# A change to a kernel

A Trainium2 kernel in raw Bass. Each change is traced through the code before it is run; then its result is given, and at the end why.

## The inputs

From the reference program:

~~~python
D_MODEL = 1024
BATCH = 1
SEQ = 256
DEPTH = 1
D_MIX = D_MODEL
GLA_HEADS = 4
GLA_DV = (D_MIX // 2) // GLA_HEADS
GLA_DK = GLA_DV // 2
GLA_LOWRANK = 16
GLA_TAU = 16.0
GLA_CHUNK = 16
ATT_HEADS = 8
ATT_HD = (D_MIX - GLA_HEADS * GLA_DV) // ATT_HEADS
DILATIONS = ((128, 1), (512, 4), (2048, 16))
ATT_BLOCK = 128
N_GROUPS = 4
EXPERTS_PER_GROUP = 8
N_EXPERTS = N_GROUPS * EXPERTS_PER_GROUP
TOP_K = 2
D_FF_EXPERT = 512
MOE_BLOCK = 128
EPS = 1e-6
GLA_QK = GLA_HEADS * GLA_DK
GLA_V = GLA_HEADS * GLA_DV
ATT_W = ATT_HEADS * ATT_HD
IN_SIZES = (GLA_QK, GLA_QK, GLA_V, GLA_V, GLA_LOWRANK, ATT_W, ATT_W, ATT_W)
IN_SPLITS = tuple(sum(IN_SIZES[:i + 1]) for i in range(len(IN_SIZES) - 1))
IN_COLS = sum(IN_SIZES)
CTX_LEN = 256
GRID_W = 64
CHUNK = 64
HG_DK = 128
HG_HEADS = D_MODEL // HG_DK
HG_DV = D_MODEL // HG_HEADS
HG_FDIM = HG_HEADS * HG_DK
HG_VDIM = HG_HEADS * HG_DV
ML_HEADS = 4
ML_DV = D_MODEL // ML_HEADS
ML_DK = ML_DV // 2
ML_QKDIM = ML_HEADS * ML_DK
def setup_inputs(seed=0):
    out = dict(first_inputs(seed))
    for name, value in second_inputs(seed + 1).items():
        if name != "x":
            out[name + "_2"] = value
    return out
def setup_inputs(seed=0):
    import zlib
    import numpy as np
    out = dict(_drawn_inputs(seed))
    spreads = {}
    factors = {'router_group_b': 6.566,
     'router_expert_b': 3.429,
     'ctx_2': 2.771,
     'b_ada_2': 2.693,
     'norm1_g_2': 8.0,
     'norm2_g_2': 11.787,
     'hg_lb_logits_2': 6.852,
     'hg_norm_g_2': 8.0,
     'ml_conv_b_2': 64.0,
     'ml_norm_g_2': 44.694,
     'b_group_2': 20.003,
     'b_router_2': 46.504,
     'final_norm_g_2': 7.995,
     'ml_conv_w_2': 6.702}
    for name, (base, spread) in spreads.items():
        noise = np.random.default_rng([zlib.crc32(name.encode()), seed]).standard_normal(out[name].shape)
        drawn = base * np.exp(spread * noise) if base else spread * noise
        out[name] = jnp.asarray(drawn.astype(out[name].dtype))
    for name, factor in factors.items():
        out[name] = (out[name] * factor).astype(out[name].dtype)
    return out
~~~

## The kernel

This version passes the check below. Parts that the changes do not touch are left out, as marked.

~~~python
from contextlib import ExitStack, contextmanager
import concourse.bass as bass
from concourse import mybir
ALU = mybir.AluOpType
ACT = mybir.ActivationFunctionType
AX_X = mybir.AxisListType.X
F32 = mybir.dt.float32
I32 = mybir.dt.int32
U8 = mybir.dt.uint8
P = 128
D = 1024
T = 256
TT = T // P
# ... lines 14 to 17 left out
GH, GDK, GDV, GLR = 4, 64, 128, 16
AH, AHD = 8, 64
HH, HDK, HDV = 8, 128, 128
MH, MDK, MDV = 4, 128, 256
# ... lines 22 to 30 left out
        self.sem, self.n = sem, 0
# ... lines 32 to 43 left out
        def sem(name):
            sems.append(nc.alloc_semaphore(tag + name))
            return sems[-1]
# ... lines 47 to 69 left out
    c.ps = stack.enter_context(nc.psum_tensor("ps", [P, 8, BANK], F32))
# ... lines 71 to 82 left out
    c.S = c.states[:, 0:2 * D].rearrange("p (d n) -> p d n", d=2)
# ... lines 84 to 91 left out
def both_ways(eng, dst, src, sem):
    nonc = dict(allow_slow_non_contiguous=True)
    eng.dma_start(dst[:, 0, :], by_col(src), **nonc).then_inc(sem, 16)
    eng.dma_start(dst[:, 1, :], src.rearrange("o (p k) -> p (o k)", k=KD), **nonc).then_inc(sem, 16)
# ... lines 96 to 116 left out
def load_one(c, sp, sems, u, which, W, e=None, third=None):
    e = bass.ds(u, 1) if e is None else e
# ... lines 119 to 123 left out
    dst = c.ring[:, slot, :] if u < 2 else third[:, which, :]
    sp.dma_start(dst.rearrange("p (o n) -> p o n", o=1), src).then_inc(sems[slot], 16)
# ... lines 126 to 130 left out
def keep_busy(c, pe, bank, n):
    for _ in range(n):
        pe.matmul(c.ps[:, bank, 0:P], c.ident[:], c.ident[:], start=True, stop=True, skip_group_check=True)
# ... lines 134 to 136 left out
def mixer1(c, t, mod):
    nc, ps, h = c.nc, c.ps, c.h
    with phase(nc, "m1_") as (st, sb, sem):
# ... lines 140 to 143 left out
        sq = sb("sq", [P, D])
        gcol = sb("gcol", [P, KD])
        stat = sb("stat", [P, 2, 16])
# ... lines 147 to 186 left out
        hjunk = (gv[:].rearrange("p t n -> p (t n)"), sq)
# ... lines 188 to 200 left out
        s_sq, s_stat, s_rstd, s_n = sem("squares"), sem("stat"), sem("rstd"), sem("normed")
# ... lines 202 to 269 left out
        def _(pool):
# ... lines 271 to 282 left out
            pool.tensor_tensor(stat[:, 1, 0:TT], stat[:, 0, 0:TT], c.neg_half[:, 0:TT], ALU.pow).then_inc(s_rstd, 1)
# ... lines 284 to 300 left out
            pool.tensor_tensor(stat[:, 1, 0:8], stat[:, 0, 0:8], c.neg_half[:, 0:8], ALU.pow).then_inc(s_orstd, 1)
# ... lines 302 to 317 left out
        def _(pe):
            pe.wait_ge(s_ident, 1)
            keep_busy(c, pe, 4, 30)
# ... lines 321 to 326 left out
            def project(j, ks=range(KD)):
# ... lines 328 to 338 left out
                else:
                    if kind == "lr":
                        pe.wait_ge(s_lrw, 96)
                    for k in ks:
                        if j == 0 and k % 2 == 0:
                            pe.wait_ge((s_nTa, s_nTd)[(k // 2) % 2], k // 4 + 1)
                        first, end = k == 0, k == KD - 1
                        if kind == "T":
                            last = pe.matmul(ps[:, bank, 0:T], w[:, k, i * P:(i + 1) * P], nT[:, k, :], start=first, stop=end)
                        elif kind == "N":
                            last = pe.matmul(ps[:, bank, :], nT[:, k, i * P:(i + 1) * P], w[:, k, :], start=first, stop=end)
# ... lines 350 to 530 left out
            keep_busy(c, pe, 7, 4)
        @block.scalar
        def _(act):
# ... lines 534 to 539 left out
            act.activation(junk, h[:, 1, :], ACT.Square, accum_out=stat[:, 0, 1:2]).then_inc(s_sq, 1)
            act.wait_ge(s_rstd, 1)
            act.activation(n[:, 1, :], h[:, 1, :], ACT.Copy, scale=stat[:, 1, 1:2]).then_inc(s_n, 1)
            act.wait_ge(s_gain, 16)
            for b in (0, 2):
                act.wait_ge(s_tr, b + 1)
                for k in (2 * b, 2 * b + 1):
                    ins = act.activation(nT[:, k, :], ps[:, b, (k % 2) * T:(k % 2 + 1) * T], ACT.Copy, scale=gcol[:, k:k + 1])
# ... lines 548 to 554 left out
            def take(j):
# ... lines 556 to 558 left out
                if kind == "T":
                    dst = (aqT, akT)[x][:, i, :] if x < 2 else (qT, kT)[i // 2][:, i % 2, :]
                    scale = GDK ** -0.5 if x == 2 and i < 2 else 1.0
                    ins = act.activation(dst, ps[:, bank, 0:T], ACT.Copy, scale=scale)
                elif kind == "N":
                    dst = {3: gr, 4: gv, 5: av}[x][:, i, :]
                    ins = act.activation(dst, ps[:, bank, :], ACT.Silu if x == 3 else ACT.Copy)
                elif kind == "lr":
                    ins = act.activation(lrT[:], ps[:, bank, 0:T], ACT.Copy)
# ... lines 568 to 570 left out
            def exps(it):
                s = (S0[:], S1)[it]
                act.wait_ge(s_sub, it + 1)
                act.activation(s, s, ACT.Exp, scale=AHD ** -0.5).then_inc(s_exp, 1)
            def level(l):
# ... lines 576 to 578 left out
                act.activation(d[:, :, 0, :], d[:, :, 0, :], ACT.Exp, scale=-1.0 / 16).then_inc(s_E, 1)
                act.activation(d[:, :, 1, :], d[:, :, 1, :], ACT.Exp, scale=1.0 / 16).then_inc(s_E, 1)
# ... lines 581 to 592 left out
            link(act.activation(az[:], az[:], ACT.Exp, scale=-1.0))
            act.activation(az[:], az[:], ACT.Ln, bias=1.0).then_inc(s_ln, 1)
            take(16)
            for g, (it, jt, half) in enumerate(PT_GROUPS):
                act.wait_ge(s_PT, g + 1)
                hs = slice(half * 4, half * 4 + 4)
                dst = PT1[:, hs, :] if jt else PT0[:, hs, it * P:(it + 1) * P]
                act.activation(dst, ps[:, g % 4, :].rearrange("p (a n) -> p a n", a=4), ACT.Copy).then_inc(s_PTe, 1)
# ... lines 601 to 604 left out
            act.activation(mpart[:], ps[:, 7, :], ACT.Copy).then_inc(s_mptk, 1)
# ... lines 606 to 614 left out
            for b in range(2):
                act.wait_ge(s_pv, b + 1)
                act.activation(catA[:, 2 * b:2 * b + 2, :].rearrange("p k n -> p (k n)"), ps[:, 4 + b, :], ACT.Copy).then_inc(s_pvtk, 1)
            act.wait_ge(s_msum, 1)
            for r in range(2):
                ins = act.activation(c.modc[:, r, :].rearrange("p (i q) -> p q i", q=4),
                                     ps[:, 6, 0:4 * KD].rearrange("p (q i r) -> p q i r", q=4, r=2)[:, :, :, r], ACT.Copy)
# ... lines 622 to 629 left out
            for tt in range(TT):
                act.wait_ge(s_ctr, tt + 1)
                act.activation(catG[:, :, tt * P:(tt + 1) * P], ps[:, 2 + tt, :].rearrange("p (k n) -> p k n", k=4), ACT.Copy).then_inc(s_cT, 1)
            act.wait_ge(s_crs, 2)
            for tt in range(TT):
                act.activation(xc[:, tt, :], xc[:, tt, :], ACT.Copy, scale=hstat[:, 1, 6 + tt:7 + tt]).then_inc(s_cxn, 1)
# ... lines 636 to 640 left out
            def take_hT(g):
# ... lines 642 to 644 left out
                act.activation(hT[:, 4 * half:4 * half + ks, tile * P:(tile + 1) * P], ps[:, g, 0:ks * P].rearrange("p (k n) -> p k n", k=ks),
                               ACT.Copy).then_inc(s_hca, 1)
# ... lines 647 to 655 left out
        def _(dve):
# ... lines 657 to 661 left out
            dve.tensor_tensor_reduce(sq[:], h[:, 0, :], h[:, 0, :], 1.0, 0.0, ALU.mult, ALU.add, stat[:, 0, 0:1]).then_inc(s_sq, 1)
            dve.wait_ge(s_sq, 2)
            dve.tensor_scalar(stat[:, 0, 0:TT], stat[:, 0, 0:TT], 1.0 / D, EPS, ALU.mult, ALU.add).then_inc(s_stat, 1)
            dve.wait_ge(s_rstd, 1)
            dve.tensor_scalar(n[:, 0, :], h[:, 0, :], stat[:, 1, 0:1], None, ALU.mult).then_inc(s_n, 1)
# ... lines 667 to 678 left out
            for tt in range(TT):
                dd = (dist, part)[tt]
                ct, mt, tmp = cnt[:, tt, :], add[:, tt, :], sq[:, 0:T]
                m4, m16 = sq[:, 512:768].bitcast(I32), sq[:, 768:1024].bitcast(I32)
# ... lines 683 to 770 left out
            for i2 in range(TT):
                dve.wait_ge(s_og, i2 + 1)
                link(dve.tensor_copy(n[:, i2, 0:512], ps[:, i2, :]))
                link(dve.tensor_tensor(sq[:, 0:512], n[:, i2, 0:512], n[:, i2, 0:512], ALU.mult))
                link(dve.tensor_reduce(stat[:, 0, i2 * 4:i2 * 4 + 4], sq[:, 0:512].rearrange("p (a n) -> p a n", a=4), AX_X, ALU.add))
            dve.tensor_scalar(stat[:, 0, 0:8], stat[:, 0, 0:8], 1.0 / GDV, EPS, ALU.mult, ALU.add).then_inc(s_ostat, 1)
            dve.wait_ge(s_orstd, 1)
            dve.wait_ge(s_gn, 16)
            for i2 in range(TT):
                o = n[:, i2, 0:512].rearrange("p (a n) -> p a n", a=4)
                link(dve.tensor_tensor(o, o, stat[:, 1, i2 * 4:i2 * 4 + 4][:, :, None].to_broadcast([P, 4, P]), ALU.mult))
# ... lines 782 to 796 left out
def context(c, t, sb, sem, nT, sq, wide):
    ps = c.ps
# ... lines 799 to 829 left out
    V = big[:].rearrange("p (t d) -> p t d", t=TT)
# ... lines 831 to 836 left out
    XW = T + 2
# ... lines 838 to 841 left out
    K = (two(sq[:, 0:512]), two(kwF[:, 2 * XW:2 * XW + 512]))
    kdT = tuple(ap.rearrange("p (x t n) -> p x t n", x=2, t=TT) for ap in (sq[:, 512:1024], kwF[:, 2 * XW + 512:2 * XW + 1024]))
    Kc = (two(sq[:, 0:512]), two(big[:, 5 * T:7 * T]))
    sg = two(sq[:, 512:1024])
# ... lines 846 to 861 left out
    def sp_half(sp, v):
        g, second = unit(v)
        a = cols[g - 2]
        sp.dma_start(half[:, second, :].rearrange("p (k n) -> p k n", k=KD // 2),
                     t["w_in_2"][0, second * 512:second * 512 + 512, a:a + 512].rearrange("(k p) n -> p k n", p=P)).then_inc(s_w[second], 16)
        if g in ROWED and not second:
            sp.dma_start(brow2, t["b_in_2"][:, a:a + 512]).then_inc(s_row, 16)
    def sp_step(sp, i):
        for v in range(2, HALVES):
            if STEP[v - 2] + 2 == i:
                g, second = unit(v - 2)
                if second:
# ... lines 874 to 888 left out
    def act_rows(act):
        act.wait_ge(s_gm, 2)
        for b in range(4):
            act.wait_ge(s_xt, b + 1)
            for k in (2 * b, 2 * b + 1):
                ins = act.activation(nT[:, k, :], ps[:, b, (k % 2) * T:(k % 2 + 1) * T], ACT.Identity,
                                     scale=mcol[:, 0, k:k + 1], bias=c.modc[:, 1, k:k + 1])
            ins.then_inc(s_n, 1)
    def act_gates(act):
# ... lines 898 to 901 left out
        act.activation(LI, ps[0:MH, 6, :].rearrange("p (d n) -> p d n", d=2), ACT.Copy).then_inc(s_rows, 1)
        act.activation(LF, ps[0:MH, 7, :].rearrange("p (d n) -> p d n", d=2), ACT.Copy).then_inc(s_rows, 1)
# ... lines 904 to 963 left out
    def pe_main(pe, i):
# ... lines 965 to 969 left out
        g, second = unit(v)
# ... lines 971 to 980 left out
        w = half[:, second, :].rearrange("p (k n) -> p k n", k=KD // 2)
        if not second:
# ... lines 983 to 986 left out
        for b in (6, 7):
            if g in ROWED:
                for k in range(KD // 2):
                    k8 = 4 * second + k
                    mm = pe.matmul(ps[:, b, :], nT[:, k8, (b - 6) * P:(b - 5) * P], w[:, k, :], start=(k8 == 0), stop=(k8 == KD - 1),
                                   skip_group_check=True)
                if not second:
                    mm = pe.matmul(ps[:, b, :], c.ones[0:1, :], brow2, start=False, stop=False, skip_group_check=True)
            else:
                for j in range(2):
                    for k in range(KD // 2):
                        k8, at = 4 * second + k, (2 * (b - 6) + j) * P
                        mm = pe.matmul(ps[:, b, j * T:(j + 1) * T], w[:, k, at:at + P], nT[:, k8, :], start=(k8 == 0 and j == 0), stop=(k8 == KD - 1),
                                       skip_group_check=True)
            if second:
                mm.then_inc(s_fill[b], 1)
        if not second:
            mm.then_inc(s_first, 1)
    def act_early(act, i, last=False):
        if i == 2:
            act.wait_ge(s_az, 1)
            c.ach(act, act.activation(az, az, ACT.Exp, scale=-1.0))
# ... lines 1009 to 1015 left out
        for what, g, r in late if last else early[i]:
            a = units[g][1]
            if what == "hf_tr":
                act.wait_ge(s_fill[6 + r], nth[what, g, r, 6 + r])
                act.activation(kdT[r].rearrange("p x t n -> p (x t n)"), ps[:, 6 + r, :], ACT.Copy).then_inc(s_take[6 + r], 1)
            elif what == "C":
                for d in range(2):
                    act.wait_ge(s_fill[6 + d], nth[what, g, r, 6 + d])
                    act.activation(c.C[:, d, 2 * a + r, :], ps[:, 6 + d, 0:VW], ACT.Copy).then_inc(s_take[6 + d], 1)
            elif what == "states":
                d, h0 = a // 2, 4 * (a % 2) + 2 * r
                act.wait_ge(s_fill[6 + r], nth[what, g, r, 6 + r])
                act.activation(c.S[:, d, h0 * P:(h0 + 2) * P], ps[:, 6 + r, 0:2 * P], ACT.Copy).then_inc(s_take[6 + r], 1)
# ... lines 1029 to 1032 left out
    def act_main(act, i):
# ... lines 1034 to 1037 left out
        g, second = unit(at_step[i])
        kind, a = units[g]
        if not second:
# ... lines 1041 to 1046 left out
        for j in range(2):
# ... lines 1048 to 1051 left out
            elif kind == "mv":
                ins = act.activation(Vm[:, :, j, 0:MDV], two(ps[:, b, :]), ACT.Copy)
            elif kind == "hv":
                ins = act.activation(V[:, j, 512 * a:512 * a + 512], ps[:, b, :], ACT.Copy)
            else:
                d, h0 = a // 2, 4 * (a % 2) + 2 * j
                for h2 in range(2):
                    src = ps[:, b, h2 * T:(h2 + 1) * T]
                    act.activation(Fb[j][:, h2, 1:T + 1], src, ACT.Sigmoid, bias=c.bias2[:, 1 + d, h0 + h2:h0 + h2 + 1])
                    ins = act.activation(K[j][:, h2, :], src, ACT.Sigmoid, scale=-1.0, bias=nbF[:, d, h0 + h2:h0 + h2 + 1])
# ... lines 1062 to 1066 left out
    def dve_step(dve, i):
# ... lines 1068 to 1113 left out
        if i in at_step and unit(at_step[i])[1] and units[unit(at_step[i])[0]][0] in ("mk", "hf"):
# ... lines 1115 to 1118 left out
            if kind == "mk":
                for j in range(2):
                    ch = 2 * a + j
                    src, dst = Xc[:, j * XW:j * XW + T + 4], Kc[g][:, j, :]
                    link(dve.tensor_scalar(dst, src[:, 0:T], cw[:, 0, ch:ch + 1], cb[:, ch:ch + 1], ALU.mult, ALU.add))
                    for w in range(1, CONV_W):
                        ins = dve.scalar_tensor_tensor(dst, src[:, w:w + T], cw[:, w, ch:ch + 1], dst, ALU.mult, ALU.add)
# ... lines 1126 to 1149 left out
def moe(c, t, w, last):
    nc, ps, h = c.nc, c.ps, c.h
    with phase(nc, w["tag"]) as (st, sb, sem):
# ... lines 1153 to 1158 left out
        if mod is not None:
            gate_m = sb("gate_m", [P, 256])
        frow = sb("final_row", [P, D])
        n = sb("n", [P, TT, D])
        third = c.three if SETS == 3 else None
        if SETS == 3:
            nT, sq = third[:, 1, 0:KD * T].rearrange("p (k n) -> p k n", k=KD), third[:, 0, 0:D]
        else:
            nT = sb("nT", [P, KD, T])
            sq = sb("sq", [P, D])
        stat = sb("stat", [P, 2, 4])
# ... lines 1170 to 1185 left out
        both = sb("both", [P, TT, NE])
# ... lines 1187 to 1214 left out
        y = sb("y", [P, 256])
        x = context(c, t, sb, sem, nT, sq, wide) if "context" in w else None
        s_router, s_frow, s_gm = sem("router_in"), sem("final_row_in"), sem("gate_in")
        s_first, s_uph, s_tot = [sem(f"first_half_in{j}") for j in range(2)], sem("half_up_done"), sem("totals_done")
        s_sq, s_stat, s_rstd, s_n = sem("squares"), sem("stat"), sem("rstd"), sem("normed")
        s_tr, s_nTa, s_nTd, s_lg, s_lgtk = sem("tr"), sem("nT_even"), sem("nT_odd"), sem("lg_done"), sem("lg_taken")
        s_gd, s_ge, s_vd, s_ve, s_iota, s_ie = (sem(x) for x in ("gdiff", "gexp", "vdiff", "vexp", "iota", "iota_experts"))
        s_hot, s_pos, s_slot, s_rows, s_rtk = (sem(x) for x in ("hot", "pos_done", "slots", "rows_done", "rows_taken"))
        s_table = sem("block_table")
        sems = w["sems"]
        s_w1, s_w3, s_w2 = sems[0:3 * SETS:3], sems[1:3 * SETS:3], sems[2:3 * SETS:3] + sems[3 * SETS:]
        s_half = [sem(f"second_half_in{j}") for j in range(4)]
        downs = [c.ring[:, 2, :], c.ring[:, 5, :]] + ([third[:, 2, :]] if SETS == 3 else []) + [c.states[:, 0:KD * FF]]
        ONCE = SETS == 2
        DOWNS = len(downs) - ONCE
        LEAD = DOWNS - SETS
        ROTATE = (0, 1, 2, 0, 1, 2) if ONCE else ()
        down_at = lambda i: ROTATE[i] if i < len(ROTATE) else i % DOWNS
        next_down = lambda i: next((j for j in range(i + 1, STATIC) if down_at(j) == down_at(i)), None)
        down_nth = lambda i: sum(down_at(j) == down_at(i) for j in range(i + 1))
        down_uses = lambda u: sum(down_at(j) == u for j in range(STATIC))
        s_up, s_gather, s_comb, s_xm, s_down = (sem(x) for x in (
            "up_done", "gather_done", "combine_done", "x_scaled", "down_done"))
        s_silu, s_xg, s_y = sem("silu_done"), sem("x_transposed"), sem("y_taken")
        s_g, s_gT, s_Gt, s_xT, s_Gw = (sem(x) for x in ("g_ready", "gT_ready", "Gt_ready", "xT_ready", "Gw_ready"))
# ... lines 1240 to 1245 stand in the diff
        def count(eng):
            eng.wait_ge(s_table, 1)
            return eng.value_load(npair_i[0:1, 0:1], min_val=1, max_val=(MAXBLK - STATIC) // 2)
        block = st.enter_context(nc.Block())
        @block.sync
        def _(sp):
            def load_down(i):
                e = bass.ds(i, 1)
                sp.dma_start(downs[down_at(i)].rearrange("p (o n) -> p o n", o=1),
                             W[2][0, e].rearrange("o (p k) f -> p o (k f)", k=KF)).then_inc(s_w2[down_at(i)], 16)
            def load_expert(i):
                u, e, done = i % SETS, bass.ds(i, 1), i - SETS + 1
                if done == 1:
                    for half in range(2):
                        sp.wait_ge((s_uph, s_up)[half], 1)
                        cs = slice(half * KD * FF // 2, (half + 1) * KD * FF // 2)
                        for which in range(2):
                            sp.dma_start(c.ring[:, which, cs].rearrange("p (o n) -> p o n", o=1),
                                         W[which][0, e].rearrange("o (p k) f -> p o (k f)", k=KD)[:, :, cs]).then_inc((s_first, sems)[half][which], 16)
                else:
                    sp.wait_ge(s_up, done)
                    load_one(c, sp, sems, u, 0, W, e, third)
                    load_one(c, sp, sems, u, 1, W, e, third)
                later = next_down(i - SETS)
                if later is not None:
# ... lines 1271 to 1274 left out
            if mod is not None:
                for m in range(4):
                    at = 5 * D + m * 256
                    sp.dma_start(gate_m[32 * m:32 * m + 32, :], row_view(mod, at, at + 256, 32)).then_inc(s_gm, 16)
            sp.dma_start(frow[:], t[w["fg"]].rearrange("(o d) -> o d", o=1).to_broadcast([P, D])).then_inc(s_frow, 16)
            for i in range(SETS, STATIC):
                load_expert(i)
                if x is not None:
                    x.sp_step(sp, i)
            def load_last(u, e, done):
                sp.wait_ge(s_up, done)
                for half in range(2):
                    cs = slice(half * KD * FF // 2, (half + 1) * KD * FF // 2)
                    for which in range(2):
                        sp.dma_start(c.ring[:, 3 * u + which, cs].rearrange("p (o n) -> p o n", o=1),
                                     W[which][0, e].rearrange("o (p k) f -> p o (k f)", k=KD)[:, :, cs]).then_inc((sems[3 * u + which], s_half[2 * u + which])[half], 16)
                sp.wait_ge(s_down, done)
                load_one(c, sp, sems, u, 2, W, e)
            pairs = count(sp)
            er = sp.alloc_register(w["tag"] + "expert")
            def expert_of(i):
                sp.load(er, eid_i[0:1, bass.ds(i, 1)])
                return bass.ds(sp.snap(er), 1)
            with sp.Fori(0, pairs) as q:
                for u in range(2):
# ... lines 1300 to 1309 stand in the diff
                    m2_load(c, sp, t, p)
                sp.wait_ge(s_down, 2 * pairs + STATIC)
                m2_load(c, sp, t, 2)
        @block.gpsimd
        def _(pool):
            link = lambda ins: c.pch(pool, ins)
            pool.iota(ie[:], [[1, NE]], base=0, channel_multiplier=0, allow_small_or_imprecise_dtypes=True).then_inc(s_ie, 1)
            link(pool.iota(ibx[:], [[1, MAXBLK - NE]], base=0, channel_multiplier=0, allow_small_or_imprecise_dtypes=True))
            link(pool.iota(ip_i[:], [[0, 1]], base=0, channel_multiplier=1))
            link(pool.memset(tri[:], 1.0))
            pool.affine_select(out=tri[:], in_=tri[:], compare_op=ALU.is_gt, fill=0.0, base=0,
                               pattern=[[1, P]], channel_multiplier=-1).then_inc(s_iota, 1)
            if x is not None:
                x.pool_start(pool)
# ... lines 1324 to 1329 stand in the diff
            link(pool.tensor_scalar(c.rowb[:, 0:TT], stat[:, 0, 0:TT], 1.0 / D, EPS, ALU.mult, ALU.add))
            link(pool.tensor_scalar(stat[:, 1, 2:4], c.rowb[:, 0:TT], EPS, None, ALU.mult))
            pool.wait_ge(s_out, 2)
            link(pool.tensor_scalar(stat[:, 0, 2:4], stat[:, 0, 2:4], 1.0 / D, None, ALU.mult))
            link(pool.tensor_tensor(stat[:, 1, 2:4], stat[:, 1, 2:4], stat[:, 0, 2:4], ALU.add))
            link(pool.tensor_tensor(c.hsq[:], stat[:, 1, 2:4], c.neg_half[:, 0:TT], ALU.pow))
        @block.tensor
        def _(pe):
            def residual():
                for m in range(4):
                    mm = pe.matmul(ps[:, m, :].rearrange("p (t n) -> p t n", t=TT), c.ident[:], h[:, :, m * 256:(m + 1) * 256],
                              start=True, stop=False, skip_group_check=True)
                mm.then_inc(s_comb, 1)
            if x is not None:
                x.pe_transposes(pe)
                keep_busy(c, pe, 7, 14)
            else:
                residual()
            pe.wait_ge(s_hot, 1)
            pe.wait_ge(s_iota, 1)
            pe.matmul(ps[:, 4, 0:2 * NE], tri[:], both[:].rearrange("p t e -> p (t e)"), start=True, stop=False, skip_group_check=True)
            pe.matmul(ps[:, 4, NE:2 * NE], c.ones[:], both[:, 0, :], start=False, stop=True, skip_group_check=True).then_inc(s_pos, 1)
            pe.matmul(ps[:, 6, 0:NE], c.ones[:], both[:, 0, :], start=True, stop=False, skip_group_check=True)
            pe.matmul(ps[:, 6, 0:NE], c.ones[:], both[:, 1, :], start=False, stop=True, skip_group_check=True).then_inc(s_tot, 1)
            def gather():
# ... lines 1355 to 1359 left out
            def combine():
                for tt in range(TT):
                    for m in range(4):
                        r = slice(32 * m, 32 * m + 32)
                        mm = pe.matmul(ps[:, m, tt * 256:(tt + 1) * 256], GwT[r, tt * P:(tt + 1) * P], y[r, :],
                                       start=False, stop=False, skip_group_check=True)
                mm.then_inc(s_comb, 1)
            pe.wait_ge(s_n, 2)
            pe.wait_ge(s_Gt, 1)
            gather()
            keep_busy(c, pe, 7, 4 if x is not None else 8)
            def expert(i, q, u):
                here = c.ring[:, 3 * u:3 * u + 3, :] if u < 2 else third[:]
                w13 = here[:, 0:2, :].rearrange("p w (k f) -> p w k f", k=KD)
                known = isinstance(i, int)
                down = down_at(i) if known else u
                w2 = downs[down].rearrange("p (k f) -> p k f", k=KF)
                pe.wait_ge(s_xT, i + 1)
                pe.wait_ge(s_g, i + 1)
                for k in range(KD):
                    if known and k == 0:
                        pe.wait_ge(s_w1[u], 16 * q + 16)
                        pe.wait_ge(s_w3[u], 16 * q + 16)
                        if i == SETS:
                            pe.wait_ge(s_first[0], 16)
                            pe.wait_ge(s_first[1], 16)
                    elif not known and k % 4 == 0:
                        if k == 0:
# ... lines 1388 to 1393 stand in the diff
                        mm = pe.matmul(ps[32 * j:32 * j + 32, 4, 0:256].rearrange("p (w f) -> p w f", w=2),
                                       xT[:, k, :], w13[:, :, k, j * P:(j + 1) * P],
                                       start=(k == 0), stop=(k == KD - 1))
                    if known and i == 0 and k == KD // 2 - 1:
                        mm.then_inc(s_uph, 1)
                mm.then_inc(s_up, 1)
                first, second = known and i == 0, known and i == 1
                if first:
                    if x is not None:
                        x.pe_taken(pe)
                        residual()
                elif x is not None and known:
                    x.pe_early(pe, i)
# ... lines 1407 to 1416 stand in the diff
                pe.wait_ge(s_w2[down], 16 * down_nth(i) if known else 16 * q + (16 * down_uses(u) + 16))
                for j in range(KF):
                    for m in range(4):
                        mm = pe.matmul(ps[32 * m:32 * m + 32, 5, 0:256], gT[:, j, :],
                                       w2[:, j, m * 256:(m + 1) * 256], start=(j == 0), stop=(j == KF - 1))
                mm.then_inc(s_down, 1)
                if first:
                    pe.wait_ge(s_slot, 1)
                    for v in range(8):
                        mm = pe.transpose(ps[:, 6 + v // 4, (v % 4) * P:(v % 4 + 1) * P], wide[:, v, :], c.ident[:])
                    mm.then_inc(s_rows, 1)
                if x is not None and second:
                    pe.wait_ge(s_rtk, 2)
                    x.pe_gates(pe)
                    x.pe_moves(pe)
                    x.pe_main(pe, i)
            for i in range(STATIC):
                expert(i, i // SETS, i % SETS)
            pairs = count(pe)
            with pe.Fori(0, pairs) as q:
                for u in range(2):
                    expert(2 * q + (STATIC + u), q, u)
            pe.wait_ge(s_Gw, 2 * pairs + (STATIC + 1))
            pe.wait_ge(s_y, 2 * pairs + (STATIC + 1))
            combine()
            if not last:
                keep_busy(c, pe, 5, 26)
        @block.scalar
        def _(act):
            for tt in range(TT):
                act.activation(n[:, tt, :], h[:, tt, :], ACT.Copy, scale=c.hsq[:, tt:tt + 1]).then_inc(s_n, 1)
            act.wait_ge(s_gd, 1)
            act.activation(gtmp[:], gtmp[:], ACT.Exp).then_inc(s_ge, 1)
            if x is not None:
# ... lines 1451 to 1453 left out
            gated = ACT.Silu if x is None else ACT.Sigmoid
            act.activation(act_g[:], c.ones[:], gated).then_inc(s_y, 1)
            def expert(i):
                known = isinstance(i, int)
                act.wait_ge(s_up, i + 1)
                act.wait_ge(s_g, i + 1)
                act.wait_ge(s_y, i + 1)
                act.activation(act_g[:], ps[:, 4, 0:P], gated).then_inc(s_silu, 1)
                if x is not None and known:
                    x.act_early(act, i)
                def take_y():
                    act.wait_ge(s_down, i + 1)
                    act.wait_ge(s_comb, i + 1)
                    act.activation(y[:], ps[:, 5, 0:256], ACT.Copy).then_inc(s_y, 1)
                second = known and i == 1
                if x is not None and second:
                    take_y()
                    x.act_gates(act)
                if x is not None and known:
                    x.act_main(act, i)
                if mod is None and not second:
                    take_y()
            for i in range(STATIC):
                expert(i)
            pairs = count(act)
            with act.Fori(0, pairs) as q:
                for u in range(2):
                    expert(2 * q + (STATIC + u))
            act.wait_ge(s_comb, 2 * pairs + (STATIC + 1))
# ... lines 1483 to 1488 stand in the diff
                        act.wait_ge(s_end, 2)
                    for tt in range(TT):
                        at = 4 * tt + 2 * x2
                        act.activation(nT[:, at:at + 2, :], acc(tt, 2 - 2 * x2, 4 - 2 * x2), ACT.Square,
                                       accum_out=part[:, tt, x2:x2 + 1]).then_inc(s_sum, 1)
                act.wait_ge(s_end, 4)
                act.activation(n[:, 1, :], h[:, 1, :], ACT.Square, accum_out=stat[:, 0, 3:4]).then_inc(s_out, 1)
        @block.vector
        def _(dve):
            link = lambda ins: c.vch(dve, ins)
            by_k = lambda v: v[:, 1, :, None].to_broadcast([P, KD, SLOTS])
            def take_x(j):
                dve.wait_ge(s_gather, j + 1)
                dve.transpose(xg[:], ps[:, 5, 0:256].rearrange("p (s k) -> p k s", k=KD)).then_inc(s_xg, 1)
                dve.wait_ge(s_xg, j + 1)
                if mod is None:
                    dve.tensor_tensor(xT[:], xg[:], by_k(gain), ALU.mult).then_inc(s_xT, 1)
                else:
                    dve.tensor_tensor(xT[:], xg[:], by_k(gain), ALU.mult).then_inc(s_xm, 1)
                    dve.wait_ge(s_xm, j + 1)
                    dve.tensor_tensor(xT[:], xT[:], by_k(shift), ALU.add).then_inc(s_xT, 1)
            dve.wait_ge(c.s_lg, ready)
            dve.wait_ge(c.s_small, SMALL)
            dve.wait_ge(c.s_gain, w["gains"])
            two = lambda v: v.rearrange("p (x e) -> p x e", x=2)
# ... lines 1514 to 1580 left out
            dve.memset(Gw2[:], 0.0).then_inc(s_Gw, 1)
# ... lines 1582 to 1588 left out
            def rows():
                dve.wait_ge(s_rows, 1)
                if x is not None:
# ... lines 1592 to 1604 left out
            def expert(i):
# ... lines 1606 to 1609 left out
                if x is not None:
# ... lines 1611 to 1631 left out
                dve.tensor_tensor(GwT[:], GwT[:], Gw2[:], ALU.add).then_inc(s_Gw, 1)
                dve.wait_ge(s_Gt, i + 3)
                step(VO - 1, dve.tensor_scalar(slot[:], slot[:], -float(SLOTS), None, ALU.add))
                dve.wait_ge(s_Gw, i + 2)
                step(VO, dve.tensor_scalar(sp_[:], sp_[:], float(SLOTS), None, ALU.add))
                if x is not None and isinstance(i, int):
# ... lines 1638 to 1640 left out
                if mod is not None:
                    dve.wait_ge(s_down, i + 1)
                    dve.tensor_tensor(y[:], ps[:, 5, 0:256], gate_m[:], ALU.mult).then_inc(s_y, 1)
            if mod is not None:
                dve.wait_ge(s_gm, 64)
            for i in range(STATIC):
                expert(i)
            pairs = count(dve)
            with dve.Fori(0, pairs) as q:
                for u in range(2):
                    expert(2 * q + (STATIC + u))
            dve.wait_ge(s_comb, 2 * pairs + (STATIC + 1))
            by_m = lambda ap: ap.rearrange("p (m n) -> p m n", m=4)
            if not last:
                dve.wait_ge(s_frow, 16)
                for m in range(4):
                    cs = slice(m * 256, m * 256 + 256)
                    if m == 2:
                        dve.wait_ge(s_sum, 2)
                    dve.tensor_tensor(h[:, :, cs], ps[:, m, :].rearrange("p (t n) -> p t n", t=TT),
                                      frow[:, None, cs].to_broadcast([P, TT, 256]), ALU.mult).then_inc(s_end, 1)
                dve.wait_ge(s_end, 4)
                dve.tensor_tensor_reduce(sq[:], h[:, 0, :], h[:, 0, :], 1.0, 0.0, ALU.mult, ALU.add, stat[:, 0, 2:3]).then_inc(s_out, 1)
                return
            for tt in range(TT):
                hv = sq[:, 512 * tt:512 * tt + 256]
                link(dve.tensor_copy(hv, ps[:, 3, tt * 256:(tt + 1) * 256]))
                dve.tensor_tensor_reduce(sq[:, 512 * tt + 256:512 * tt + 512], hv, hv, 1.0, 0.0, ALU.mult, ALU.add, part[:, tt, 1:2]).then_inc(s_sum, 1)
            dve.wait_ge(s_sum, 4)
            link(dve.tensor_reduce(stat[:, 0, 0:TT], part[:], AX_X, ALU.add))
# ... lines 1671 to 1679 stand in the diff
M2_PIECES = [("w_in_2", a) for a in (O_HQ, O_HQ + 512, O_HF, O_HF + 512, O_HF + 1024, O_HF + 1536, O_HV, O_HV + 512, O_HG, O_HG + 512,
                                     O_MQ, O_MQ + 512, O_MV, O_MV + 512, O_MG, O_MG + 512, O_P11, O_P12, O_P11 + 512, O_P12 + 512)] + \
            [(w, a) for w in ("w_branch_a_2", "w_branch_b_2", "w_out_2") for a in (0, 512)] + \
            [("w_ada_2", a) for a in (3 * D, 3 * D + 512, 4 * D, 4 * D + 512, 2 * D, 2 * D + 512, 5 * D, 5 * D + 512)]
ADA2 = 26
M2_SLOTS = ((0, ADA2, ADA2 + 2, ADA2 + 3, ADA2 + 4, ADA2 + 5, ADA2 + 6, ADA2 + 7, 24), (1, ADA2 + 1, 6, 9, 12, 15, 18, 21, 25),
            (2, 4, 7, 10, 13, 16, 19, 22), (3, 5, 8, 11, 14, 17, 20, 23))
M2_AT = {p: 4 * turn + slot for slot, ps in enumerate(M2_SLOTS) for turn, p in enumerate(ps)}
M2_BEFORE = {p: ps[turn] for ps in M2_SLOTS for turn, p in enumerate(ps[1:])}
M2_ISSUE = (ADA2, ADA2 + 1, ADA2 + 2, 4, ADA2 + 3, 5, 6, 7, ADA2 + 4, 8, 9, 10, 11, 12, 13, 14, 15, 16, 17, 18, 19, ADA2 + 5, 20, ADA2 + 6, 21, 22, ADA2 + 7,
            23, 24, 25)
def mixer2(c, t, mod):
    nc, ps, h = c.nc, c.ps, c.h
    with phase(nc, "m2_") as (st, sb, sem):
        NLV = len(LEVELS) + 1
        VW = MDV + 1
        SC = MDK ** -0.5
        ROWS = T // GRID_W
        PADW = T + CONV_W - 1
        S, C, mctx, lb, oml = c.S, c.C, c.mctx, c.lb, c.oml
        by_k = lambda v: v.rearrange("p (k n) -> p k n", k=KD)
        nT, nTp = by_k(c.three[:, 2, 0:KD * T]), by_k(c.three[:, 2, KD * T:])
        yaT, Vb = by_k(c.three[:, 1, 0:KD * T]), c.three[:, 1, KD * T:]
        Qb = c.three[:, 0, :]
        qT = yaT
# ... lines 1705 to 1717 left out
        V = Vb.rearrange("p (t d) -> p t d", t=TT)
# ... lines 1719 to 1722 left out
        X = FT[:, 0:8 * PADW].rearrange("p (a n) -> p a n", a=8)
        QK = FT[:, 2080:4128].rearrange("p (a n) -> p a n", a=8)
# ... lines 1725 to 1753 left out
        stat = sb("stat", [P, 2, 16])
# ... lines 1755 to 1774 left out
        s_ys, s_yr, s_silu, s_y, s_ytr, s_ya = (sem(a) for a in ("y_stat", "y_rstd", "hg_gate", "y_ready", "y_tr", "yaT"))
# ... lines 1776 to 1786 left out
        s_fl, s_flt, s_sg, s_B, s_yt, s_out = (sem("mg_" + a) for a in ("filler", "filler_taken", "sigmoids", "B", "yT", "out"))
# ... lines 1788 to 1822 left out
        def _(sp):
# ... lines 1824 to 1836 left out
            sp.wait_ge(s_out, 2)
            load_one(c, sp, c.s_e2, 0, 0, W)
            load_one(c, sp, c.s_e2, 2, 1, W, third=c.three)
            sp.wait_ge(s_out, 4)
            load_one(c, sp, c.s_e2, 0, 1, W)
        @block.gpsimd
        def _(pool):
# ... lines 1844 to 1880 left out
            pool.tensor_tensor(stat[:, 1, :], stat[:, 0, :], c.neg_half[:], ALU.pow).then_inc(s_yr, 1)
            pool.wait_ge(s_y, 2)
# ... lines 1883 to 1917 left out
            pool.tensor_tensor(stat[:, 1, 0:TT], stat[:, 0, 0:4:2], stat[:, 0, 1:4:2], ALU.add).then_inc(s_hrs, 1)
            pool.wait_ge(s_hrs, 1)
            pool.tensor_scalar(stat[:, 1, 0:TT], stat[:, 1, 0:TT], 1.0 / D, EPS, ALU.mult, ALU.add).then_inc(s_hrs, 1)
            pool.wait_ge(s_hrs, 2)
            pool.tensor_tensor(c.hsq[:], stat[:, 1, 0:TT], c.neg_half[:, 0:TT], ALU.pow).then_inc(s_hrs, 1)
            pool.wait_ge(s_hrs, 3)
        @block.tensor
        def _(pe):
# ... lines 1926 to 2052 left out
            pe.wait_ge(s_y, 2)
# ... lines 2054 to 2147 left out
            for half in range(2):
                w = arrived(pe, 24 + half)
                for tile in range(TT):
# ... lines 2151 to 2153 left out
                    mm.then_inc(s_out, 1)
# ... lines 2155 to 2186 left out
            keep_busy(c, pe, 7, 8)
        @block.scalar
        def _(act):
            act.activation(n[:, 1, :], h[:, 1, :], ACT.Copy, scale=c.hsq[:, 1:2]).then_inc(s_n1, 1)
            act.wait_ge(s_gm, 2)
            for b in (0, 2):
                act.wait_ge(s_tr, b + 1)
                for k in (2 * b, 2 * b + 1):
                    act.activation(nT[:, k, :], ps[:, b, (k % 2) * T:(k % 2 + 1) * T], ACT.Identity,
                                   scale=mcol[:, 0, k:k + 1], bias=c.modc[:, 0, k:k + 1]).then_inc(s_nTa, 1)
            act.wait_ge(s_n, 1)
            act.wait_ge(s_r1, 1)
            for tt in range(TT):
                act.activation(h[:, tt, :], h[:, tt, :], ACT.Copy, scale=c.rowb[:, tt:tt + 1]).then_inc(s_hsc, 1)
# ... lines 2201 to 2203 left out
            def take_ada(b, bank):
                act.wait_ge(s_as, b + 1)
                act.activation(ada_rows, ps[:, bank, :], ACT.Copy).then_inc(s_atk, 1)
                act.wait_ge(s_atk, b + 1)
            def first_keys(j):
                d, a = divmod(j, HH)
                act.wait_ge(s_f, 2 * j + 2)
                act.activation(K1[:, a, d::2], K[:, d, a, d::2], ACT.Copy).then_inc(s_km, 1)
# ... lines 2212 to 2214 left out
            for j in range(2 * HH):
# ... lines 2216 to 2219 left out
                act.activation(K[:, d, a, :], z, ACT.Sigmoid, scale=-1.0, bias=nbT[:, 1 + d, a:a + 1]).then_inc(s_ptk, 1)
# ... lines 2221 to 2227 left out
            for l in range(2, NLV):
                for hg in range(2):
# ... lines 2230 to 2232 left out
                    for d in range(2):
                        ins = act.activation(halves(Km[:, hs, :])[:, :, d, :], halves(K[:, d, hs, :])[:, :, d, :], ACT.Copy)
# ... lines 2235 to 2247 left out
            act.activation(LI, ps[0:MH, 0, :].rearrange("p (d n) -> p d n", d=2), ACT.Copy).then_inc(s_rows, 1)
            act.activation(LF, ps[0:MH, 4, :].rearrange("p (d n) -> p d n", d=2), ACT.Copy).then_inc(s_rows, 1)
# ... lines 2250 to 2252 left out
            c.ach(act, act.activation(az, az, ACT.Exp, scale=-1.0))
# ... lines 2254 to 2257 left out
            for d in range(2):
                act.activation(az[:, d, :], MM[:, d, :], ACT.Exp, scale=-1.0, bias=mctx[:, d, :]).then_inc(s_ex, 1)
            act.activation(LF, LF, ACT.Exp).then_inc(s_ex, 1)
            for b in range(4):
                act.wait_ge(s_ytr, b + 1)
                act.activation(yaT[:, 2 * b:2 * b + 2, :].rearrange("p k n -> p (k n)"), ps[:, 4 + b, :], ACT.Copy).then_inc(s_ya, 1)
            act.wait_ge(s_cv, 8)
            act.activation(QK, QK, ACT.Silu).then_inc(s_qk, 1)
            def exps(m):
                d, a = munits[m]
                act.wait_ge(s_mx, m + 1)
                for jt in range(TT):
                    act.activation(Et[:, m % 2, jt, :], Et[:, m % 2, jt, :], ACT.Exp, scale=-1.0, bias=cols[:, 0, jt, d, a:a + 1]).then_inc(s_E, 1)
            def take_filler(f):
# ... lines 2272 to 2277 left out
                else:
                    ins = act.activation(A[:, 4 * (i - 4) + j, :], src, ACT.Copy)
                ins.then_inc(s_flt, 1)
            exps(0)
            for m, (d, a) in enumerate(munits):
                for tile in range(TT):
# ... lines 2284 to 2287 left out
                    act.activation(r[:, e % 2, :], ps[:, 5 + 2 * (e % 2), 0:VW], ACT.Copy, scale=cols[:, 1, tile, d, a:a + 1]).then_inc(s_r, 1)
# ... lines 2289 to 2298 left out
            for b in (0, 2):
                act.wait_ge(s_ymt, b + 1)
                for x in range(2):
                    act.activation(ybT[:, 2 * b + x, :].rearrange("p (r q) -> p q r", r=ROWS),
                                   ps[:, 4 + b, x * T:(x + 1) * T].rearrange("p (q r) -> p q r", r=ROWS), ACT.Copy).then_inc(s_yb, 1)
# ... lines 2304 to 2308 left out
            def squares(g):
                half, tile = divmod(g, 2)
                at = 2 * tile + half
                act.activation(junk[:, g * 512:g * 512 + 512], h[:, tile, half * 512:half * 512 + 512], ACT.Square,
                               accum_out=stat[:, 0, at:at + 1]).then_inc(s_hsq, 1)
# ... lines 2314 to 2316 left out
            for g in range(3):
                half, tile = divmod(g, 2)
                act.wait_ge(s_hT, g + 1)
                act.activation(hT[:, 4 * half:4 * half + 4, tile * P:(tile + 1) * P], ps[:, g, :].rearrange("p (k n) -> p k n", k=4),
                               ACT.Copy).then_inc(s_hca, 1)
# ... lines 2322 to 2324 left out
        def _(dve):
# ... lines 2326 to 2366 left out
            def first(d):
# ... lines 2368 to 2371 left out
            def scale(l):
# ... lines 2373 to 2388 left out
            def tokens(j):
# ... lines 2390 to 2394 left out
                dst = V[:, tile, cs] if j < 4 else gate_in[:, tile, cs]
                dve.tensor_tensor(dst, ps[:, 6 + j % 2, :], bv[:, q % 2, :], ALU.add).then_inc(s_ttk, 1)
# ... lines 2397 to 2432 left out
            first(0)
# ... lines 2434 to 2438 left out
            first(1)
            gather_A(0)
            scale(2)
# ... lines 2442 to 2448 left out
            for l in range(3, NLV + 1):
                scale(l)
# ... lines 2451 to 2458 left out
            def conv(j):
                dve.wait_ge(s_xtk, j + 1)
                src, dst = X[:, j], QK[:, j, :]
                link(dve.tensor_scalar(dst, src[:, 0:T], cw[:, 0, j:j + 1], cb[:, j:j + 1], ALU.mult, ALU.add))
                for w in range(1, CONV_W):
                    ins = dve.scalar_tensor_tensor(dst, src[:, w:w + T], cw[:, w, j:j + 1], dst, ALU.mult, ALU.add)
# ... lines 2465 to 2487 left out
            for hg in range(2):
                for tile in range(TT):
# ... lines 2490 to 2493 left out
                    link(dve.tensor_reduce(stat[:, 0, tile * 8 + hg * 4:tile * 8 + hg * 4 + 4],
                                           sqs.rearrange("p (a n) -> p a n", a=4), AX_X, ALU.add))
            dve.tensor_scalar(stat[:, 0, :], stat[:, 0, :], 1.0 / HDV, EPS, ALU.mult, ALU.add).then_inc(s_ys, 1)
# ... lines 2497 to 2502 left out
            for tile in range(TT):
                yv = y[:, tile, :].rearrange("p (a n) -> p a n", a=HH)
                link(dve.tensor_tensor(yv, yv, stat[:, 1, tile * 8:tile * 8 + 8][:, :, None].to_broadcast([P, HH, HDV]), ALU.mult))
                dve.tensor_tensor(y[:, tile, :], y[:, tile, :], gate[:, tile, :], ALU.mult).then_inc(s_y, 1)
            for a in range(MH):
                link(dve.tensor_copy(sel[:, a, :], c.ident[0:MH, a:a + 1].to_broadcast([MH, P])))
            def values(j):
# ... lines 2510 to 2513 left out
                if j < 4:
                    dst = Vm[:, tile, 2 * q:2 * q + 2, 0:MDV]
                    dve.tensor_tensor(dst, ps[:, j % 4, :].rearrange("p (a n) -> p a n", a=2),
                                      bv[:, q % 2, :].rearrange("p (a n) -> p a n", a=2), ALU.add).then_inc(s_vtk, 1)
                else:
                    dst = gate_m[:, tile, (q - 2) * 512:(q - 2) * 512 + 512]
                    dve.tensor_tensor(dst, ps[:, j % 4, :], bv[:, q % 2, :], ALU.add).then_inc(s_vtk, 1)
# ... lines 2521 to 2545 left out
            for m, (d, a) in enumerate(munits):
# ... lines 2547 to 2562 left out
                for tile in range(TT):
# ... lines 2564 to 2569 left out
                    dst = y_m[:, tile, a * MDV:(a + 1) * MDV]
                    if d == 0:
                        ins = dve.tensor_scalar(dst, hh[:, 0:MDV], den[:, 0:1], None, ALU.mult)
                    else:
                        ins = dve.scalar_tensor_tensor(dst, hh[:, 0:MDV], den[:, 0:1], dst, ALU.mult, ALU.add)
                    ins.then_inc(s_cmb, 1)
                    dve.wait_ge(s_cmb, q + 1)
                    if d == 1:
                        link(dve.tensor_tensor_reduce(hh[:, 0:MDV], dst, dst, 1.0, 0.0, ALU.mult, ALU.add,
# ... lines 2579 to 2612 left out
            for half in range(2):
                cs = slice(half * 512, half * 512 + 512)
                for tile in range(TT):
                    dve.wait_ge(s_out, 2 * half + tile + 1)
# ... lines 2617 to 2671 left out
~~~

## The check

Each version is built for the chip and then run in the instruction-level simulator with its race detector on. The run must end, and the outputs must be finite and agree with the reference within bounds. A version can fail by a data race, a semaphore race, a deadlock, NaN or inf, wrong values, a read of memory that it has not written, or a refusal by the build. The simulator fills memory that was never written with NaN and refuses most reads of bytes that still belong to an earlier tile.

## Change 1, to the kernel above

~~~diff
--- before.py
+++ after.py
@@ -1240,6 +1240,7 @@
         s_vo = sem("vector_order")
         s_sum, s_end = sem("end_squares"), sem("end_rows")
         s_out = sem("out_done")
+        s_scaled, s_row0 = sem("half_scaled"), sem("half_row_ready")
         VO = 5 if x is None else 6
         W = [t[w[x]] for x in ("w1", "w3", "w2")]
         acc = lambda tt, a, b: ps[:, a:b, tt * 256:(tt + 1) * 256]
@@ -1300,10 +1301,11 @@
                     load_last(u, expert_of(2 * q + (STATIC + u)), 2 * q + (STATIC + u - 1))
             if last:
                 o = t["out"].rearrange("b (t p) d -> p (b t) d", p=P)
-                for tt in range(TT):
-                    sp.wait_ge(s_end, tt + 1)
-                    sp.dma_start(o[:, tt, :], n[:, tt, :]).then_inc(s_out, 16)
-                sp.wait_ge(s_out, 16 * TT)
+                sp.wait_ge(s_end, 1)
+                sp.dma_start(o[:, 0, :], n[:, 0, :]).then_inc(s_out, 16)
+                sp.wait_ge(s_end, 2)
+                sp.dma_start(o[:, 1, 512:D], n[:, 1, 512:D]).then_inc(s_out, 16)
+                sp.wait_ge(s_out, 16 * 3)
             else:
                 sp.wait_ge(s_up, 2 * pairs + STATIC)
                 for p in (0, 1, 3):
@@ -1324,6 +1326,9 @@
             if last:
                 pool.wait_ge(s_stat, 1)
                 pool.tensor_tensor(stat[:, 1, 0:TT], stat[:, 0, 0:TT], c.neg_half[:, 0:TT], ALU.pow).then_inc(s_rstd, 1)
+                pool.wait_ge(s_frow, 16)
+                pool.wait_ge(s_scaled, 1)
+                pool.tensor_tensor(n[:, 1, 0:512], sq[:, 0:512], frow[:, 0:512], ALU.mult).then_inc(s_row0, 1)
                 return
             pool.wait_ge(s_sum, 4)
             link(pool.tensor_tensor(stat[:, 0, 0:TT], part[:, :, 0], part[:, :, 1], ALU.add))
@@ -1388,6 +1393,10 @@
                             pe.wait_ge(s_w1[u], 16 * q + (16 * TURNS + 16))
                             pe.wait_ge(s_w3[u], 16 * q + (16 * TURNS + 16))
                         else:
+                            pe.wait_ge(s_y, i + 1)
+                            pe.wait_ge(s_Gw, i + 1)
+                            combine()
+                            keep_busy(c, pe, 7, 5)
                             pe.wait_ge(s_half[2 * u], 16 * q + 16)
                             pe.wait_ge(s_half[2 * u + 1], 16 * q + 16)
                     for j in range(4):
@@ -1407,10 +1416,10 @@
                 pe.wait_ge(s_Gt, i + 2)
                 pe.wait_ge(s_y, i + 1)
                 gather()
-                if not first:
+                if known and not first:
                     pe.wait_ge(s_Gw, i + 1)
                     combine()
-                    if x is not None and known and not second:
+                    if x is not None and not second:
                         x.pe_main(pe, i)
                 pe.wait_ge(s_gT, i + 1)
                 pe.wait_ge(s_xg, i + 2)
@@ -1483,6 +1492,10 @@
             if last:
                 for tt in range(TT):
                     act.activation(nT[:, 4 * tt:4 * tt + 3, :], acc(tt, 0, 3), ACT.Square, accum_out=part[:, tt, 0:1]).then_inc(s_sum, 1)
+                act.wait_ge(s_rstd, 1)
+                act.activation(sq[:, 0:512].rearrange("p (m n) -> p m n", m=2), acc(1, 0, 2), ACT.Copy, scale=stat[:, 1, 1:2]).then_inc(s_scaled, 1)
+                act.wait_ge(s_row0, 1)
+                act.dma_start(t["out"].rearrange("b (t p) d -> p (b t) d", p=P)[:, 1, 0:512], n[:, 1, 0:512]).then_inc(s_out, 16)
             else:
                 for x2 in range(2):
                     if x2:
@@ -1671,9 +1684,8 @@
             dve.tensor_scalar(stat[:, 0, 0:TT], stat[:, 0, 0:TT], 1.0 / D, EPS, ALU.mult, ALU.add).then_inc(s_stat, 1)
             dve.wait_ge(s_rstd, 1)
             dve.wait_ge(s_frow, 16)
-            for tt in range(TT):
-                dst = n[:, tt, :]
-                dve.scalar_tensor_tensor(by_m(dst), acc(tt, 0, 4), stat[:, 1, tt:tt + 1], by_m(frow[:]), ALU.mult, ALU.mult).then_inc(s_end, 1)
+            dve.scalar_tensor_tensor(by_m(n[:, 0, :]), acc(0, 0, 4), stat[:, 1, 0:1], by_m(frow[:]), ALU.mult, ALU.mult).then_inc(s_end, 1)
+            dve.scalar_tensor_tensor(by_m(n[:, 1, :])[:, 2:4], acc(1, 2, 4), stat[:, 1, 1:2], by_m(frow[:])[:, 2:4], ALU.mult, ALU.mult).then_inc(s_end, 1)
 def m2_load(c, sp, t, p):
     name, a = M2_PIECES[p]
     load_cols(c, sp, c.s_m2, M2_AT[p] % 4, t[name], a)
~~~

### Trace

1. Hunks, in order.
 - Two semaphores, `s_scaled` and `s_row0`, are allocated in `moe`.
 - The SP output in the `last` phase is split: row tile 0 whole, row tile 1 only columns 512:D, then `s_out >= 48`.
 - Pool, `last` branch: after the pow, waits on `s_frow` and `s_scaled`, then `n[:, 1, 0:512] = sq[:, 0:512] * frow[:, 0:512]`, then `s_row0`.
 - PE, unknown experts, at k == 4: waits on `s_y` and `s_Gw`, `combine()` into banks 0-3, and five filler matmuls in bank 7.
 - PE, after `gather()`: the old combine now runs only for known experts.
 - ACT, `last`: waits `s_rstd`, scales `acc(1, 0, 2)` into `sq[:, 0:512]`, waits `s_row0`, issues a DMA to `out`.
 - DVE, `last`: tile 0 over all four banks, tile 1 over banks 2 and 3 only.

2. Semaphores and SP. Does `s_out` reach 48? SP issues two DMAs and ACT one, each +16, so 48 is the full sum and the wait can pass only when all three have landed. `s_end` gets +1 from each DVE instruction, so waits of 1 and 2 match. `s_scaled` and `s_row0` each have one increment and one wait of 1. The `s_out` waits in Pool sit after `return`, on the other path. Output coverage is tile 0 whole, tile 1 0:512 from ACT and 512:1024 from SP: complete and disjoint.

3. Does the moved combine keep the `s_comb` count? `residual()` gives 1; experts 1 to STATIC-1 give one each; each dynamic expert i still gives exactly one, now at k == 4 instead of after `gather()`; the final `combine()` gives one. After expert i's combine the value is i + 1, which is what ACT's `act.wait_ge(s_comb, i + 1)` expects, and the final waits of `2 * pairs + (STATIC + 1)` hold.

4. Can the earlier combine deadlock? At i = STATIC it needs `s_y >= STATIC + 1`. The first `s_y` comes from the `act_g` warm-up, and expert j supplies number j + 2, so expert STATIC-1 is the supplier. With `mod` None its `take_y` needs `s_down >= STATIC` and `s_comb >= STATIC`, both from PE work before expert STATIC. With `mod` set, DVE needs `s_down` of the same expert. `s_Gw >= STATIC + 1` comes from the `GwT` update in expert STATIC-1; lines 1611 to 1631 are left out, but PE has already passed `s_xT >= i + 1` and `s_g >= i + 1`, which come from that DVE expert. A middle trip, i = STATIC + 3, has the same distances. No printed wait forms a cycle.

5. Does combine disturb the open group in bank 4? The up group writes bank 4 with `start=(k == 0)`; at k == 4 it is half done. Combine writes banks 0-3 with `start=False`, and the fillers set `start=True` in bank 7. The Trainium skill's PSUM page limits the clearing of written-bits to the bank and quadrants written, so bank 4 keeps its partial sums. `mm` in `expert` is its own local, and the `s_up` increment remains on the last up matmul.

6. Is bank 7 free for the fillers? Its context readers printed are ACT copies in `act_early` and `act_main` of known experts. ACT runs them before `take_y` of the same expert on its FIFO queue, and the `s_y` wait stands before the fillers. For the other phase, the row transposes in banks 6 and 7 belong to expert 0, and DVE reads them before later experts' `s_Gw`, as far as printed lines show. Closed on what is printed.

7. Buffers `y` and `GwT`. For `mod` None, `take_y(i)` waits `s_comb >= i + 1`, the combine inside expert i, so `y` is not overwritten early. The DVE wait before the `GwT` overwrite is in left-out lines; the combine only moves earlier and keeps its number, so any wait on that number still covers it.

8. SBUF in the tail. `sq[:, 0:512]` was last written by DVE as `hv` and its product for tt = 0. DVE then waits `s_sum >= 4`, writes `stat`, raises `s_stat`; Pool raises `s_rstd`; ACT waits for it. So ACT's write to `sq` is ordered after those accesses. `stat[:, 1, 1:2]` is Pool's output under `s_rstd`. The shapes are [P, 2, 256] on both sides. Pool reads `sq` after `s_scaled` and `frow` after `s_frow`, all SBUF, legal for GpSimd. DVE writes `n[:, 1, 512:1024]`, Pool `n[:, 1, 0:512]`: disjoint. The ACT DMA waits `s_row0`.

9. PSUM in the tail: who reads which bank when? Before the change, ACT squared `acc(tt, 0, 3)`, banks 0-2, while DVE copied from `ps[:, 3, ...]`, bank 3: separate banks. After it, DVE's sequence is `dve.wait_ge(s_rstd, 1)`, `dve.wait_ge(s_frow, 16)`, then `acc(0, 0, 4)`, which is banks 0, 1, 2, 3, columns 0:256, all 128 partitions. ACT's sequence is `act.wait_ge(s_rstd, 1)`, then `acc(1, 0, 2)`, banks 0 and 1, columns 256:512, all 128 partitions.

10. Does any line order those two reads? Both are released by the same `s_rstd` increment. `frow` was loaded far earlier, so `s_frow` delays nothing. ACT does not wait for `s_end`; DVE does not wait for `s_scaled`. The columns are disjoint, but the Trainium skill's PSUM page says that ScalarE and VectorE reads of one bank and quadrant collide even on disjoint columns, with an error and wrong data. DVE starts in bank 0 and ACT starts in bank 0, so the overlap is direct. The non-last tail guards just this: `act.wait_ge(s_end, 2)` and `dve.wait_ge(s_sum, 2)` around banks 0-1 and 2-3. DVE's second instruction reads banks 2 and 3 only, which ACT does not touch by then.

11. Weighing. The combine move, the counts, SBUF ordering and output coverage hold on the printed lines. The unordered ACT and DVE reads of banks 0 and 1 after `s_rstd` are present on every schedule. The forecast is a PSUM bank conflict reported as a race at the end of the last phase; the remaining doubt is whether the detector counts two reads.

Verdict before the run: it fails with a data race (chance of passing: 10 in 100).

### Result

The version failed with a data race.

~~~text
PsumBankConflict: PSUM bank conflict (core 0): DVE READ(ps) and the earlier Activation READ(ps) both use PSUM bank 0, partitions 0-31, and nothing orders them: the earlier instruction is Activation instruction #466 and engine DVE is only synchronized with Activation instructions through #465.
Prior Instruction I-11852 : ACT Activation wait:S[e2_rstd]>=1 out=[dt.float32@expert_set_2_set:[[12288, 128], [1, 512]]] in=[dt.float32@ps_set+256:[[4096, 128], [512, 2], [1, 256]], 0, dt.float32@e2_stat_set+5:[[8, 128], [1, 1]], 0] func=ActivationFunctionType.Copy  update:S[e2_half_scaled]++1
Current Instruction I-13067 : DVE TensorScalarPtr wait:S[e2_final_row_in]>=16 out=[dt.float32@e2_n_set:[[2048, 128], [1, 1024]]] in=[dt.float32@ps_set:[[4096, 128], [512, 4], [1, 256]], dt.float32@e2_stat_set+4:[[8, 128], [1, 1]], dt.float32@e2_final_row_set:[[1024, 128], [1, 1024]]] op0=AluOpType.mult reverse0=False op1=AluOpType.mult reverse1=False apply_transpose=False is_tensor_scalar_addr=False is_scalar_tensor_tensor=True is_tensor_tensor_scan=False negate_second_output=False  update:S[e2_end_rows]++1
~~~

## Trying a fix

Step 10 found this fault. The message's Activation instruction #466 is the scale of `acc(1, 0, 2)`; DVE, synchronized only through #465, reads `acc(0, 0, 4)`. A DVE wait on `s_scaled` orders them; a wait in ACT would delay Pool and the output DMA behind it.

~~~diff
--- before.py
+++ after.py
@@ -1685,4 +1685,5 @@
             dve.wait_ge(s_rstd, 1)
             dve.wait_ge(s_frow, 16)
+            dve.wait_ge(s_scaled, 1)
             dve.scalar_tensor_tensor(by_m(n[:, 0, :]), acc(0, 0, 4), stat[:, 1, 0:1], by_m(frow[:]), ALU.mult, ALU.mult).then_inc(s_end, 1)
             dve.scalar_tensor_tensor(by_m(n[:, 1, :])[:, 2:4], acc(1, 2, 4), stat[:, 1, 1:2], by_m(frow[:])[:, 2:4], ALU.mult, ALU.mult).then_inc(s_end, 1)
~~~

ACT raises `s_scaled` when its read of banks 0 and 1 completes, so DVE's read of banks 0 to 3 follows it. ACT needs only `s_rstd`, so the new wait closes no cycle, and no count changes. Pool still works beside DVE on disjoint columns of `n`. The remaining risk is a later fault in the split output that the first one hid, which the printed waits make unlikely. Chance of passing: 91 in 100.

The patched version passed the check.

The run confirms that the wait on `s_scaled` closes the conflict and that no later fault stops this version; the patched version was not run on a chip. The patch gives up overlap between ACT's scaling and both DVE instructions. The tile 1 instruction on banks 2 and 3 could stand before the wait, but SP, which counts `s_end` in tile order, would then have to be mended too.

## Why change 1 failed

The deciding rule is the one in the Trainium skill's PSUM page that step 10 applies: ScalarE and VectorE accesses to one bank and quadrant at once collide, read against read and disjoint columns included.

Before the change `dve.wait_ge(s_sum, 4)` was enough, because ACT read no PSUM in this phase after its Square instructions. A chip could give wrong output when the reads overlap: the page reports `PSUM_COLLISION` and mostly wrong reads.

The trace in hindsight. The trace's forecast was right. Steps 9 and 10 decided it, with the banks and the missing wait.

Step 6 is incomplete in "ACT runs them before `take_y` of the same expert": for i == 1, `take_y()` precedes `act_gates`. It leaves out this bank 7 reader, `act_gates`, which copies `ps[0:MH, 7, :]`. Its conclusion survives where `mod` is None, since the dynamic experts wait on an `s_y` that ACT raises for expert STATIC-1, after those copies in its queue.

Steps 4, 6 and 7 partly rest on left-out DVE lines, and step 10's claim that `s_frow` delays nothing is a guess that the race does not need. The first result settles the closing doubt: the checker counts two reads. The patched version keeps the moved combine.

To carry over. When a change lets two of TensorE, ScalarE and VectorE access PSUM, list the banks and quadrants each instruction spans. Where they share one, look for a wait that orders the two engines, even when both only read and the columns differ; a wait of both on one earlier semaphore is not such an order.
